# A change to a kernel

A Trainium2 kernel in raw Bass. Each change is traced through the code before it is run; then its result is given, and at the end why.

## The inputs

From the reference program:

~~~python
D_MODEL = 4096
BATCH = 1
SEQ = 256
DEPTH = 1
D_MIX = D_MODEL
W_LRU = D_MIX // 2
W_ATT = D_MIX - W_LRU
LRU_BLOCKS = 16
LRU_BW = W_LRU // LRU_BLOCKS
CONV_W = 4
C_RG = 8.0
N_HEADS = 16
HEAD_DIM = W_ATT // N_HEADS
GRID_W = 64
WIN_R = 8
WIN_C = 16
EPS = 1e-6
D_IN = 2 * W_LRU + 4 * W_ATT
kernel_name = "hybrid_rglru_natten_parallel_heads"
_drawn_inputs = setup_inputs
def setup_inputs(seed: int = 0) -> dict:
    key = jax.random.key(seed)
    ks = jax.random.split(key, 20)
    nrm = jax.random.normal
    f32 = jnp.float32
    u = jax.random.uniform(ks[12], (DEPTH, 2, W_LRU), f32, 0.9, 0.999)
    a0 = u ** (1.0 / C_RG)
    return {
        "x": nrm(ks[0], (BATCH, SEQ, D_MODEL), f32),
        "c": nrm(ks[1], (BATCH, D_MODEL), f32),
        "norm_g": 1.0 + 0.01 * nrm(ks[2], (DEPTH, D_MODEL), f32),
        "w_ada": nrm(ks[3], (DEPTH, D_MODEL, 3 * D_MODEL), f32) * (0.5 * D_MODEL ** -0.5),
        "b_ada": 0.01 * nrm(ks[4], (DEPTH, 3 * D_MODEL), f32),
        "w_in": nrm(ks[5], (DEPTH, D_MODEL, D_IN), f32) * D_MODEL ** -0.5,
        "conv_w": nrm(ks[6], (DEPTH, CONV_W, W_LRU), f32) * CONV_W ** -0.5,
        "conv_b": 0.01 * nrm(ks[7], (DEPTH, W_LRU), f32),
        "lru_wa": nrm(ks[8], (DEPTH, 2, LRU_BLOCKS, LRU_BW, LRU_BW), f32) * LRU_BW ** -0.5,
        "lru_ba": 0.01 * nrm(ks[9], (DEPTH, 2, W_LRU), f32),
        "lru_wx": nrm(ks[10], (DEPTH, 2, LRU_BLOCKS, LRU_BW, LRU_BW), f32) * LRU_BW ** -0.5,
        "lru_bx": 0.01 * nrm(ks[11], (DEPTH, 2, W_LRU), f32),
        "lru_lambda": jnp.log(a0) - jnp.log1p(-a0),
        "rpb": 0.1 * nrm(ks[13], (DEPTH, N_HEADS, 2 * WIN_R - 1, 2 * WIN_C - 1), f32),
        "gn_lru": 1.0 + 0.01 * nrm(ks[14], (DEPTH, W_LRU), f32),
        "gn_att": 1.0 + 0.01 * nrm(ks[15], (DEPTH, W_ATT), f32),
        "w_out": nrm(ks[16], (DEPTH, D_MIX, D_MODEL), f32) * D_MIX ** -0.5,
        "final_g": 1.0 + 0.01 * nrm(ks[17], (D_MODEL,), f32),
    }
def setup_inputs(seed=0):
    import zlib
    import numpy as np
    out = dict(_drawn_inputs(seed))
    spreads = {}
    factors = {'norm_g': 8.0,
     'b_ada': 6.088,
     'conv_b': 8.0,
     'lru_wa': 3.927,
     'lru_ba': 64.0,
     'lru_bx': 64.0,
     'rpb': 7.263,
     'gn_lru': 62.898,
     'gn_att': 62.475,
     'final_g': 31.851}
    for name, (base, spread) in spreads.items():
        noise = np.random.default_rng([zlib.crc32(name.encode()), seed]).standard_normal(out[name].shape)
        drawn = base * np.exp(spread * noise) if base else spread * noise
        out[name] = __import__('jax').numpy.asarray(drawn.astype(out[name].dtype))
    for name, factor in factors.items():
        out[name] = (out[name] * factor).astype(out[name].dtype)
    return out
~~~

## The kernel

This version passes the check below. Parts that the changes do not touch are left out, as marked.

~~~python
from concourse import mybir
import concourse.bass as bass
ALU = mybir.AluOpType
ACT = mybir.ActivationFunctionType
AX = mybir.AxisListType.X
F32 = mybir.dt.float32
F32R = mybir.dt.float32r
P = 128
D = 4096
S = 256
TOK = S // P
W = 2048
D_IN = 6 * W
NB = 16
CONV_W = 4
C_RG = 8.0
NH = 16
GW = 64
ROWS = S // GW
WIN_R, WIN_C = 8, 16
NRO = 2 * ROWS - 1
RPB_W = 2 * WIN_C - 1
RO0 = WIN_R - ROWS
EPS = 1e-6
MASK = -1e30
SCALE = float(P) ** -0.5
NSB = 4
KT = D // P // NSB
SBW = KT * P
CT = 512
NT = D_IN // CT
GK = 2
GPT = KT // GK
WCH = 2
NW = 3
NG = 3
NA = 4
TPI = 3
NI = NT // TPI
API = 8
APS = NI * API
GSB = NT * GPT
NCO = D // CT
GPO = W // P // GK
GOUT = 2 * NCO * GPO
QB, KB, VB, GB, XB, GA = 8, 12, 16, 20, 0, 4
LAST = [QB, KB, VB, QB + 1, KB + 1, VB + 1, QB + 2, KB + 2, VB + 2, QB + 3, KB + 3, VB + 3,
        GB, GB + 1, GB + 2, GB + 3, 0, 1, 2, 3, GA, GA + 1, GA + 2, GA + 3]
C_C, C_NG, C_BSH, C_BSC = 0, 32, 64, 96
C_CW, C_CB, C_GNL, C_BA = 128, 192, 208, 224
C_BX, C_LAM, C_GNA = 256, 288, 320
NPAR = 336
def build(nc, x, c, norm_g, w_ada, b_ada, w_in, conv_w, conv_b, lru_wa, lru_ba, lru_wx, lru_bx,
          lru_lambda, rpb, gn_lru, gn_att, w_out, final_g, out):
    top = [(nc.sbuf_base + 31) // 32 * 32]
    def region(size):
        at = top[0]
        top[0] += (size + 31) // 32 * 32
        assert top[0] <= nc.sbuf_usable_end, top[0]
        return at
    def place(name, shape, at, dt=F32):
        return nc.alloc_sbuf_tensor_at(name, [P] + shape, dt, offset=at)
    def sem(name):
        return nc.alloc_semaphore(name)
    TB = TOK * CT * 4
    at_p = region(NT * TB)
    at_h = region(2 * KT * S * 4)
    at_h32 = region(KT * S * 4 + 32)
    at_xs = region(TOK * SBW * 4)
    at_mod = region(2 * SBW * 4)
    at_wst = region(NW * WCH * GK * CT * 4)
    at_ast = region(NA * SBW * 4)
    at_whi = region(NG * GK * CT * 4)
    at_wlo = region(NG * GK * CT * 4)
    proj = place("proj", [NT, TOK, CT], at_p)
    h_hi = place("h_hi", [KT, S], at_h, F32R)
    h_lo = place("h_lo", [KT, S], at_h + KT * S * 4, F32R)
    xs = place("xs", [TOK, SBW], at_xs)
    h32 = place("h32", [KT, S], at_h32)
    mod = place("mod", [2, SBW], at_mod)
    w_st = place("w_st", [NW, WCH, GK, CT], at_wst)
    a_st = place("a_st", [NA, SBW], at_ast)
    w_hi = place("w_hi", [NG, GK, CT], at_whi, F32R)
    w_lo = place("w_lo", [NG, GK, CT], at_wlo, F32R)
    xfull = place("xfull", [TOK, D], at_p)
    maskfill = place("maskfill", [GW * NH * NRO * GW // P], at_p + GB * TB)
    qkT = place("qkT", [2, S], at_xs)
    prob = place("prob", [2, TOK, S], at_xs + 2048)
    probT = place("probT", [2, S], at_xs + 6144)
    bias = place("bias", [2, TOK, S], at_h32)
    sig = place("sig", [TOK, CT], at_h32 + 4096)
    yB_hi = place("yB_hi", [NH, S], at_p + KB * TB, F32R)
    yB_lo = place("yB_lo", [NH, S], at_p + VB * TB, F32R)
    yA_hi = place("yA_hi", [NB, S], at_p + XB * TB, F32R)
    yA_lo = place("yA_lo", [NB, S], at_p + GA * TB, F32R)
    XPAD = S + 4
    xaT = place("xaT", [2, XPAD], at_h)
    gaS = place("gaS", [2, S], at_h + 2080)
    xc = place("xc", [2, 2, S], at_h + 4128)
    hsq = place("hsq", [2, S], at_h + 8224)
    hacc = place("hacc", [2, S], at_h + 10272)
    rv = place("rv", [2, 2, S], at_h + 12320)
    ib = place("ib", [2, 2, S], at_h + 16416)
    wa_ = place("wa_", [2, 2, S], at_h + 20512)
    fing = place("fing", [D], at_h)
    xres = place("xres", [2, TOK, CT], at_h32)
    mod2 = place("mod2", [2, SBW], at_xs)
    at_gw = region(4096)
    gate_wt = place("gate_wt", [2, 2, 2, P], at_gw)
    ident = place("ident", [P], region(512))
    ones = place("ones", [P], region(512))
    par_rows = place("par_rows", [3, P], at_gw)
    par = place("par", [NPAR], region(NPAR * 4))
    cond = place("cond", [32], region(128))
    mcols = place("mcols", [3, KT], region(96))
    coef = place("coef", [2, 32], region(256))
    tl = place("tl", [5, 32], region(640))
    st = place("st", [64], region(256))
    fss = place("fss", [TOK, NCO], region(64))
    mx = place("mx", [2, TOK], region(32))
    es = place("es", [4, TOK], region(32))
    ST_SS, ST_RT, ST_R, ST_EPS, ST_B, ST_BR, ST_A, ST_AR, ST_F, ST_FR = 0, 2, 4, 6, 8, 10, 12, 14, 16, 18
    banks = [nc.alloc_psum_tensor(f"bank{i}", [P, 512], F32) for i in range(8)]
    acc = [banks[0:2], banks[2:4], banks[4:6]]
    side = [banks[6], banks[7], banks[4], banks[5]]
    bias_img = nc.dram_tensor("bias_img", (GW, NH, NRO, GW), F32, kind="Internal").ap()
    w_landed = [sem(f"w_landed{i}") for i in range(NW)]
    a_landed = [sem(f"a_landed{i}") for i in range(NA)]
    hi_ready, lo_ready, gran_used = sem("hi_ready"), sem("lo_ready"), sem("gran_used")
    evac_done, ada_step = sem("evac_done"), sem("ada_step")
    mod_ps, mod_cols, xs_landed, xs_scaled = sem("mod_ps"), sem("mod_cols"), sem("xs_landed"), sem("xs_scaled")
    xT_ps, h32_ready, hh_ready, hl_ready = sem("xT_ps"), sem("h32_ready"), sem("hh_ready"), sem("hl_ready")
    par_landed, par_ps, par_ready, cond_ready = sem("par_landed"), sem("par_ps"), sem("par_ready"), sem("cond_ready")
    consts_ready, x_landed, rstd_ready = sem("consts_ready"), sem("x_landed"), sem("rstd_ready")
    coef_ready, eps_ready = sem("coef_ready"), sem("eps_ready")
    mask_set, mask_stored, img_stored = sem("mask_set"), sem("mask_stored"), sem("img_stored")
    bias_landed = [sem("bias_landed0"), sem("bias_landed1")]
    qkT_ps, qkT_ready, s_ps, s_ready = sem("qkT_ps"), sem("qkT_ready"), sem("s_ps"), sem("s_ready")
    p_ready, pT_ps, pT_ready, o_ps, o_ready = sem("p_ready"), sem("pT_ps"), sem("pT_ready"), sem("o_ps"), sem("o_ready")
    rinv_ready = sem("rinv_ready")
    sig_ready, z_ready, yBT_ps, yB_hi_r, yB_lo_r = sem("sig_ready"), sem("z_ready"), sem("yBT_ps"), sem("yB_hi_r"), sem("yB_lo_r")
    rB_ready, rA_ready = sem("rB_ready"), sem("rA_ready")
    xaT_ps, gaT_ps, xaT_ready, gsig_ready, gaS_ready = sem("xaT_ps"), sem("gaT_ps"), sem("xaT_ready"), sem("gsig_ready"), sem("gaS_ready")
    pad_set, xc_ready, gate_ps, ri_ready, v_ready = sem("pad_set"), sem("xc_ready"), sem("gate_ps"), sem("ri_ready"), sem("v_ready")
    gwt_landed = sem("gwt_landed")
    r_ready, m_ready, b_ready, sq_ready, scan_ready, h_ready, y_ready = sem("r_ready"), sem("m_ready"), sem("b_ready"), sem("sq_ready"), sem("scan_ready"), sem("h_ready"), sem("y_ready")
    a_ready, yA_hi_r, yA_lo_r, hacc_ready, ssA_ps = sem("a_ready"), sem("yA_hi_r"), sem("yA_lo_r"), sem("hacc_ready"), sem("ssA_ps")
    hsq_ready = sem("hsq_ready")
    gzero, gbias_landed, gate_bc_ps, gate_ready = sem("gzero"), sem("gbias_landed"), sem("gate_bc_ps"), sem("gate_ready")
    fing_landed, ixc_ready = sem("fing_landed"), sem("ixc_ready")
    xres_landed = [sem("xres_landed0"), sem("xres_landed1")]
    t3_ready, fss_ready, t4_ready, rF_ready, fin_ready, out_stored = (
        sem("t3_ready"), sem("fss_ready"), sem("t4_ready"), sem("rF_ready"), sem("fin_ready"), sem("out_stored"))
    sigc_ready, xroot_ready, lam_ready, elam_ready, fsum_ready = (
        sem("sigc_ready"), sem("xroot_ready"), sem("lam_ready"), sem("elam_ready"), sem("fsum_ready"))
    dve_step, act_step, pool_step = sem("dve_step"), sem("act_step"), sem("pool_step")
    x_v = x.rearrange("b (t p) d -> p (b t) d", p=P)
    out_v = out.rearrange("b (t p) d -> p (b t) d", p=P)
    w_in_v = w_in.rearrange("l (k p) n -> p (l k) n", p=P)
    w_ada_v = w_ada.rearrange("l (k p) n -> p (l k) n", p=P)
    w_out_v = w_out.rearrange("l (k p) n -> p (l k) n", p=P)
    b_gate = b_ada[:, 2 * D:3 * D]
    def gran_of_tile(t):
        return GPT * t
    def chunk_wait(eng, wc_slot, n):
        eng.wait_ge(w_landed[wc_slot], n)
    def proj_at(t, tok=None):
        if isinstance(t, int):
            v = proj[:, t, :, :]
        else:
            v = proj[:, bass.ds(t, 1), :, :].rearrange("p a t n -> p (a t) n")
        return v if tok is None else v[:, tok, :]
    def head(part, h, tok):
        return proj[:, part + h // 4, tok, (h % 4) * P:(h % 4 + 1) * P]
    def out_tile(o):
        return proj[:, (QB + o) if o < 4 else (GB + o - 4), :, :]
    block = nc.Block()
    with block:
        @block.sync
        def _(sp):
            def w_in_chunk(s, i, tile_col, u, half):
                base = s * NT * 2 + 2 * u + half
                n = i * (2 * TPI) + base
                k0 = s * KT + half * WCH * GK
                src = w_in_v[:, k0:k0 + WCH * GK, bass.ds(tile_col * CT, CT)]
                if not (isinstance(n, int) and n < NW):
                    sp.wait_ge(lo_ready, n * 2 - 4)
                sp.dma_start(w_st[:, base % NW, :, :, :].rearrange("p a b n -> p (a b) n"), src).then_inc(w_landed[base % NW], 16)
            def ada_dma(n0, i, q, col0):
                n = i * API + (n0 + q)
                j = i * (API // 2) + q // 2
                src = w_ada_v[:, bass.ds(j, 1), col0:col0 + SBW].rearrange("p a n -> p (a n)")
                if not (isinstance(n, int) and n < NA):
                    sp.wait_ge(ada_step, n - (NA - 1))
                sp.dma_start(a_st[:, q % NA, :], src).then_inc(a_landed[q % NA], 16)
            def ada_col(s, q):
                return (D if q % 2 == 1 else 0) + s * SBW
            for q in range(API):
                ada_dma(0, 0, q, ada_col(0, q))
# ... lines 200 to 205 left out
            def step(s, i, last):
                for n in range(2 * TPI):
                    for q in ada_with(n, last):
                        ada_dma((s + 1) * APS, i, q, ada_col(s + 1, q))
                    if not (s == 0 and isinstance(i, int) and i == 0 and n < NW):
                        w_in_chunk(s, i, i * TPI + n // 2, n // 2, n % 2)
# ... lines 212 to 217 left out
            for t in range(NT):
                for half in range(2):
# ... lines 220 to 222 left out
                    for q in gate1_with(n):
                        ada_dma(NSB * APS, q // API, q % API, 2 * D + (q % 2) * SBW)
                    w_in_chunk(s, t // TPI, LAST[t], t % TPI, half)
            for n in range(GOUT // WCH):
                tile, half = n // (GPO // WCH), n % (GPO // WCH)
                wc = NSB * NT * 2 + n
                sp.wait_ge(lo_ready, wc * 2 - 4)
                k0 = (W // P if tile < NCO else 0) + half * WCH * GK
                sp.dma_start(w_st[:, wc % NW, :, :, :].rearrange("p a b n -> p (a b) n"),
                             w_out_v[:, k0:k0 + WCH * GK, (tile % NCO) * CT:(tile % NCO + 1) * CT]).then_inc(w_landed[wc % NW], 16)
                for q in gate2_with(n):
                    cn = (NSB + 1) * APS + q
                    sp.wait_ge(ada_step, cn - (NA - 1))
                    j = q % (APS // 2)
                    col = 2 * D + (2 + q // (APS // 2)) * SBW
                    sp.dma_start(a_st[:, cn % NA, :], w_ada_v[:, j, col:col + SBW]).then_inc(a_landed[cn % NA], 16)
            for t in range(NCO):
# ... lines 240 to 243 left out
        def _(pool):
            steps = [0]
            def link(ins):
                steps[0] += 1
                ins.then_inc(pool_step, 1)
                pool.wait_ge(pool_step, steps[0])
# ... lines 250 to 257 left out
            pool.wait_ge(mask_set, 1)
            pool.dma_start(bias_img.rearrange("c h r k -> (c h r k)").rearrange("(p n) -> p n", p=P),
                           maskfill[:]).then_inc(mask_stored, 16)
            def scale_xs(s):
                pool.wait_ge(xs_landed, 16 * (s + 1))
                pool.wait_ge(rstd_ready, 1)
                for tok in range(TOK):
                    pool.tensor_scalar(xs[:, tok, :], xs[:, tok, :], st[:, ST_R + tok:ST_R + tok + 1], None,
                                       ALU.mult).then_inc(xs_scaled, 1)
            scale_xs(0)
            pool.wait_ge(mask_stored, 16)
            img = bias_img
            HALF = WIN_C // 2
            last_c = GW - WIN_C
            n_store = 0
            for ro in range(NRO):
                tab = rpb[0, :, RO0 + ro, :]
                for c0, nc_, tstep, istep, t0, k0 in (
                    (0, HALF, -1, 0, WIN_C - 1, 0),
                    (HALF, last_c + 1, 0, 1, WIN_C - 1 - HALF, 0),
                    (last_c + HALF + 1, HALF - 1, -1, 0, WIN_C - 1 - HALF - 1, last_c),
                ):
                    src = bass.AP(tensor=tab.tensor, offset=tab.offset + t0,
                                  ap=[[tab.ap[0][0], NH], [tstep, nc_], [1, WIN_C]])
                    at = img[c0, 0, ro, k0:k0 + 1]
                    dst = bass.AP(tensor=img.tensor, offset=at.offset,
                                  ap=[[NRO * GW, NH], [NH * NRO * GW + istep, nc_], [1, WIN_C]])
                    pool.dma_start(dst, src).then_inc(img_stored, 16)
                    n_store += 1
            for s in range(1, NSB):
                pool.wait_ge(xT_ps, 4 * s)
                pool.dma_start(xs[:], x_v[:, :, s * SBW:(s + 1) * SBW]).then_inc(xs_landed, 16)
                scale_xs(s)
            pool.wait_ge(mod_ps, NSB)
            pool.memset(mod[:], 0.0).then_inc(gzero, 1)
            pool.wait_ge(gzero, 1)
            pool.dma_start(mod[0:1, :, :].rearrange("p a n -> p (a n)"), b_gate[:, 0:2 * SBW]).then_inc(gbias_landed, 16)
            pool.wait_ge(img_stored, 16 * n_store)
            pool.wait_ge(hl_ready, 4 * NSB)
            for h in range(NH):
                if h >= 2:
                    pool.wait_ge(s_ready, 2 * (h - 1))
                for r in range(ROWS):
                    pool.dma_start(bias[(r % 2) * GW:(r % 2 + 1) * GW, h % 2, r // 2, :].rearrange("p (a n) -> p a n", a=ROWS),
                                   bias_img[:, h, ROWS - 1 - r:2 * ROWS - 1 - r, :]).then_inc(bias_landed[h % 2], 16)
            pool.wait_ge(gran_used, NSB * GSB)
            pool.memset(xaT[:], 0.0).then_inc(pad_set, 1)
            pool.memset(hacc[:], 0.0).then_inc(pad_set, 1)
            pool.wait_ge(pad_set, 2)
            pool.wait_ge(yB_lo_r, NH // 2)
            pool.memset(mod2[:], 0.0).then_inc(gzero, 1)
            pool.wait_ge(gzero, 2)
            pool.dma_start(mod2[0:1, :, :].rearrange("p a n -> p (a n)"), b_gate[:, 2 * SBW:4 * SBW]).then_inc(gbias_landed, 16)
            for g in range(NB // 2):
                if g >= 1:
                    pool.wait_ge(gate_ps, 2 * g)
                for k, w in enumerate((lru_wa, lru_wx)):
                    for e in range(2):
                        pool.dma_start(gate_wt[:, k, e, :, :],
                                       w[0, e, 2 * g:2 * g + 2, :, :].rearrange("n k j -> k n j")).then_inc(gwt_landed, 16)
                for e in range(2):
                    pool.wait_ge(ri_ready, 2 * g + e + 1)
                    pool.tensor_tensor(ib[:, e, :, :], ib[:, e, :, :], xc[:, g % 2, :, :], ALU.mult).then_inc(ixc_ready, 1)
                pool.wait_ge(h_ready, g + 1)
                pool.tensor_tensor(hsq[:], rv[:, 0, :, :], rv[:, 0, :, :], ALU.mult).then_inc(hsq_ready, 1)
                pool.wait_ge(hsq_ready, g + 1)
                pool.tensor_tensor(hacc[:], hacc[:], hsq[:], ALU.add).then_inc(hacc_ready, 1)
                pool.wait_ge(hacc_ready, g + 1)
            pool.wait_ge(yA_lo_r, NB // 2)
            pool.wait_ge(ssA_ps, 1)
            pool.dma_start(fing[:], final_g.rearrange("(a n) -> a n", a=1).to_broadcast([P, D])).then_inc(fing_landed, 16)
            for t in range(2):
                pool.dma_start(xres[:, t, :, :], x_v[:, :, t * CT:(t + 1) * CT]).then_inc(xres_landed[t], 16)
            for t in range(NCO):
                o = out_tile(t)
                gate = (mod if t < 4 else mod2)[:, (t % 4) // 2, (t % 2) * CT:(t % 2 + 1) * CT]
                pool.wait_ge(evac_done, NSB * NT + NCO + t + 1)
                pool.wait_ge(gate_ready, t + 1)
                for tok in range(TOK):
                    pool.tensor_tensor(o[:, tok, :], o[:, tok, :], gate, ALU.mult).then_inc(pool_step, 1)
                    steps[0] += 1
                pool.wait_ge(pool_step, steps[0])
                pool.wait_ge(xres_landed[t % 2], 16 * (t // 2 + 1))
                pool.tensor_tensor(o, o, xres[:, t % 2, :, :], ALU.add).then_inc(t3_ready, 1)
                if t + 2 < NCO:
                    pool.wait_ge(t3_ready, t + 1)
                    pool.dma_start(xres[:, t % 2, :, :], x_v[:, :, (t + 2) * CT:(t + 3) * CT]).then_inc(xres_landed[t % 2], 16)
                pool.wait_ge(fss_ready, 2 * t + 2)
                if t == 0:
                    pool.wait_ge(fing_landed, 16)
                for tok in range(TOK):
                    ins = pool.tensor_tensor(o[:, tok, :], o[:, tok, :], fing[:, t * CT:(t + 1) * CT], ALU.mult)
                ins.then_inc(t4_ready, 1)
        @block.scalar
        def _(act):
            steps = [0]
            def link(ins):
                steps[0] += 1
                ins.then_inc(act_step, 1)
                act.wait_ge(act_step, steps[0])
            def dma(dst, src):
                act.dma_start(dst, src).then_inc(par_landed, 16)
            r = par_rows
            dma(r[0:32, 0, :], c.rearrange("b (n p) -> (b n) p", p=P))
            dma(r[32:64, 0, :], norm_g.rearrange("l (n p) -> (l n) p", p=P))
            dma(r[64:128, 0, :], b_ada[:, 0:2 * D].rearrange("l (n p) -> (l n) p", p=P))
            dma(r[0:64, 1, :], conv_w.rearrange("l j (n p) -> (l j n) p", p=P))
            dma(r[64:80, 1, :], conv_b.rearrange("l (n p) -> (l n) p", p=P))
            dma(r[80:96, 1, :], gn_lru.rearrange("l (n p) -> (l n) p", p=P))
            dma(r[96:128, 1, :], lru_ba.rearrange("l e (n p) -> (l e n) p", p=P))
            dma(r[0:32, 2, :], lru_bx.rearrange("l e (n p) -> (l e n) p", p=P))
            dma(r[32:64, 2, :], lru_lambda.rearrange("l e (n p) -> (l e n) p", p=P))
            dma(r[64:80, 2, :], gn_att.rearrange("l (n p) -> (l n) p", p=P))
            act.wait_ge(par_ps, 1)
# ... lines 372 to 383 left out
            def split_hi(gr, slot_chunk, n_chunk, which, slot_gr, wait_used):
                if which == 0:
                    act.wait_ge(w_landed[slot_chunk], n_chunk)
                if wait_used:
                    act.wait_ge(gran_used, gr - (NG - 1))
                act.copy(w_hi[:, slot_gr, :, :], w_st[:, slot_chunk, which, :, :]).then_inc(hi_ready, 1)
            def split_h(s, g):
                if s > 0:
                    act.wait_ge(gran_used, s * GSB - GPT + g + 1)
                act.wait_ge(h32_ready, 4 * s + g + 1)
                act.copy(h_hi[:, 2 * g:2 * g + 2, :], h32[:, 2 * g:2 * g + 2, :]).then_inc(hh_ready, 1)
# ... lines 395 to 409 left out
            def copy_qkT(h):
                act.wait_ge(qkT_ps, h + 1)
                if h >= 1:
                    act.wait_ge(s_ps, h)
                act.copy(qkT[:].rearrange("p a n -> p (a n)"), side[2][:]).then_inc(qkT_ready, 1)
            def exps(h):
                act.wait_ge(s_ready, 2 * h + 2)
                for tok in range(TOK):
                    act.activation(prob[:, h % 2, tok, :], prob[:, h % 2, tok, :], ACT.Exp,
                                   bias=mx[:, h % 2, tok:tok + 1], accum_out=es[:, h % 4, tok:tok + 1]).then_inc(p_ready, 1)
            def copy_probT(h):
                act.wait_ge(pT_ps, h + 1)
                act.wait_ge(o_ps, h) if h >= 1 else None
                act.copy(probT[:].rearrange("p a n -> p (a n)"), side[0][:]).then_inc(pT_ready, 1)
            def scale_o(h):
                act.wait_ge(o_ps, h + 1)
                act.wait_ge(rinv_ready, h + 1)
                for tok in range(TOK):
                    ins = act.activation(head(QB, h, tok), side[1][:, tok * P:(tok + 1) * P], ACT.Copy,
                                         scale=es[:, h % 4, tok:tok + 1])
                ins.then_inc(o_ready, 1)
            def gate_sig(t):
                if t >= 1:
                    act.wait_ge(z_ready, t)
                act.activation(sig[:], proj[:, GB + t, :, :], ACT.Sigmoid).then_inc(sig_ready, 1)
            def norm_B():
                act.wait_ge(o_ready, NH)
                for tok in range(TOK):
                    link(act.activation(proj[:, VB:VB + 4, tok, :], proj[:, QB:QB + 4, tok, :], ACT.Square,
                                        accum_out=st[:, ST_B + tok:ST_B + tok + 1]))
                act.activation(st[:, ST_BR:ST_BR + 2], st[:, ST_B:ST_B + 2], ACT.Sqrt,
                               bias=st[:, ST_EPS:ST_EPS + 1], scale=1.0 / W).then_inc(rB_ready, 1)
            def yB_upper(r):
                act.wait_ge(yBT_ps, r + 1)
                for k in range(2):
                    n = 2 * r + k
                    ins = act.activation(yB_hi[:, n, :], side[2 + r % 2][:, k * S:(k + 1) * S], ACT.Copy,
                                         scale=par[:, C_GNA + n:C_GNA + n + 1])
                ins.then_inc(yB_hi_r, 1)
# ... lines 449 to 471 left out
            def lru_transposed(g):
                act.wait_ge(xaT_ps, g + 1)
                if g == 0:
                    act.wait_ge(pad_set, 2)
                else:
                    act.wait_ge(xc_ready, g)
                act.copy(xaT[:, :, 2:2 + S], side[0][:].rearrange("p (k n) -> p k n", k=2)).then_inc(xaT_ready, 1)
            def lru_gate_sigmoid(g):
                act.wait_ge(gaT_ps, g + 1)
                if g > 0:
                    act.wait_ge(y_ready, g)
                act.activation(gaS[:], side[2][:].rearrange("p (k n) -> p k n", k=2), ACT.Sigmoid).then_inc(gsig_ready, 1)
            def lru_sigmoids(g, e):
                act.wait_ge(gate_ps, 2 * g + e + 1)
                if g >= 1:
                    act.wait_ge(yA_lo_r, g)
                    act.wait_ge(hsq_ready, g)
                for k in range(2):
                    n = e * NB + 2 * g + k
                    act.activation(rv[:, e, k, :], side[(0, 3)[e]][:, k * S:(k + 1) * S], ACT.Sigmoid,
                                   bias=par[:, C_BA + n:C_BA + n + 1]).then_inc(r_ready, 1)
# ... lines 493 to 495 left out
            def lru_decay(g):
                act.wait_ge(r_ready, 4 * g + 4)
                act.wait_ge(coef_ready, 2)
                for e in range(2):
                    for k in range(2):
                        n = e * NB + 2 * g + k
                        act.activation(wa_[:, e, k, :], rv[:, e, k, :], ACT.Exp, scale=coef[:, 1, n:n + 1])
                        ins = act.activation(rv[:, e, k, :], rv[:, e, k, :], ACT.Tanh, scale=coef[:, 0, n:n + 1])
                ins.then_inc(v_ready, 1)
            def lru_root(g):
                act.wait_ge(m_ready, g + 1)
                act.activation(rv[:], rv[:], ACT.Sqrt).then_inc(sq_ready, 1)
            def yA_upper(g):
                act.wait_ge(y_ready, g + 1)
                if g % 2 == 0:
                    act.wait_ge(gaT_ps, g + 2)
                act.copy(yA_hi[:, 2 * g:2 * g + 2, :], rv[:, 1, :, :]).then_inc(yA_hi_r, 1)
            def norm_A():
                act.wait_ge(ssA_ps, 1)
                act.activation(st[:, ST_AR:ST_AR + 2], side[0][:, 0:2], ACT.Sqrt,
                               bias=st[:, ST_EPS:ST_EPS + 1], scale=1.0 / W).then_inc(rA_ready, 1)
            def gate_copy(n):
                act.wait_ge(gate_bc_ps, n + 1)
                m = mod if n < 4 else mod2
                act.copy(m[:, (n % 4) // 2, (n % 2) * CT:(n % 2 + 1) * CT], side[1 + n % 3][:]).then_inc(gate_ready, 1)
            def squares(t):
                act.wait_ge(t3_ready, t + 1)
                for tok in range(TOK):
                    if t + tok > 0:
                        act.wait_ge(fss_ready, 2 * t + tok)
                    act.activation(side[0][:], out_tile(t)[:, tok, :], ACT.Square,
                                   accum_out=fss[:, tok, t:t + 1]).then_inc(fss_ready, 1)
            for g in range(GOUT):
                for n in range(NB // 2):
                    k = g - LRU_STEP * n
                    if k == 3:
# ... lines 532 to 556 left out
        def _(dve):
            steps = [0]
            def link(ins):
                steps[0] += 1
                ins.then_inc(dve_step, 1)
                dve.wait_ge(dve_step, steps[0])
# ... lines 563 to 565 left out
            lam = par[:, C_LAM:C_LAM + 32]
            dve.scalar_tensor_tensor(out=tl[:, 0, :], in0=lam, scalar=-1.0, in1=lam, op0=ALU.mult, op1=ALU.max).then_inc(lam_ready, 1)
            def ada(n, slot, n_land, acc_t, which, cnd, first, back):
                dve.wait_ge(a_landed[slot], n_land)
                if first:
                    dve.tensor_scalar(acc_t[:, which, :], a_st[:, slot, :], cnd, None, ALU.mult).then_inc(ada_step, 1)
                    return
                dve.wait_ge(ada_step, n - (back - 1))
                dve.scalar_tensor_tensor(out=acc_t[:, which, :], in0=a_st[:, slot, :], scalar=cnd,
                                         in1=acc_t[:, which, :], op0=ALU.mult, op1=ALU.add).then_inc(ada_step, 1)
            def ada_in(s, i, q):
                n = i * API + (s * APS + q)
                j = i * (API // 2) + q // 2
                first = isinstance(i, int) and i == 0 and q < 2
                if first and s > 0:
                    dve.wait_ge(mod_ps, s)
                cnd = cond[:, j:j + 1] if isinstance(j, int) else cond[:, bass.ds(j, 1)]
                ada(n, q % NA, (i * (API // NA) + ((s * APS + q) // NA + 1)) * 16, mod, 1 - q % 2, cnd, first, 2)
            def split_lo(gr, slot_chunk, which, slot_gr):
                dve.wait_ge(hi_ready, gr + 1)
                dve.tensor_tensor(w_lo[:, slot_gr, :, :], w_st[:, slot_chunk, which, :, :],
                                  w_hi[:, slot_gr, :, :].bitcast(F32), ALU.subtract).then_inc(lo_ready, 1)
            def split_h(s, g):
                dve.wait_ge(hh_ready, 4 * s + g + 1)
                dve.tensor_tensor(h_lo[:, 2 * g:2 * g + 2, :], h32[:, 2 * g:2 * g + 2, :],
                                  h_hi[:, 2 * g:2 * g + 2, :].bitcast(F32), ALU.subtract).then_inc(hl_ready, 1)
            def evac(s, t, tile, buf):
                n = t + s * NT
                dve.wait_ge(gran_used, n * GPT + GPT)
                if s > 0:
                    dve.wait_ge(evac_done, n - (NT - 1) if s < NSB - 1 else NT * (NSB - 1))
                for tok in range(TOK):
                    if s == 0:
                        ins = dve.tensor_copy(proj_at(tile, tok), acc[buf][tok][:])
                    else:
                        ins = dve.tensor_tensor(proj_at(tile, tok), proj_at(tile, tok), acc[buf][tok][:], ALU.add)
                ins.then_inc(evac_done, 1)
            def mod_columns(s):
                dve.wait_ge(mod_ps, s + 1)
                b0 = s * KT
                link(dve.tensor_tensor(mcols[:, 2, :], side[0][:, 0:KT], par[:, C_BSC + b0:C_BSC + b0 + KT], ALU.add))
                dve.tensor_tensor(mcols[:, 1, :], side[0][:, KT:2 * KT], par[:, C_BSH + b0:C_BSH + b0 + KT], ALU.add).then_inc(mod_cols, 1)
                dve.scalar_tensor_tensor(out=mcols[:, 0, :], in0=mcols[:, 2, :], scalar=1.0,
                                         in1=par[:, C_NG + b0:C_NG + b0 + KT], op0=ALU.add, op1=ALU.mult).then_inc(mod_cols, 1)
                dve.wait_ge(mod_cols, 2 * s + 2)
            def modulate(s, r):
                dve.wait_ge(xT_ps, 4 * s + r + 1)
                if r == 0 and s > 0:
                    dve.wait_ge(hl_ready, 4 * s)
                for k in range(2):
                    n = 2 * r + k
                    ins = dve.tensor_scalar(h32[:, n, :], side[(r + 1) % 2][:, k * S:(k + 1) * S],
                                            mcols[:, 0, n:n + 1], mcols[:, 1, n:n + 1], ALU.mult, ALU.add)
                ins.then_inc(h32_ready, 1)
# ... lines 620 to 635 left out
            link(dve.scalar_tensor_tensor(out=pl, in0=pl, scalar=1.0, in1=sr, op0=ALU.add, op1=ALU.mult))
            link(dve.tensor_scalar(s2, lam, -1.0, 0.0, ALU.mult, ALU.max))
            link(dve.scalar_tensor_tensor(out=pl, in0=pl, scalar=2.0, in1=s2, op0=ALU.mult, op1=ALU.add))
            dve.tensor_scalar(coef[:, 0, :], pl, C_RG / 2, None, ALU.mult).then_inc(coef_ready, 1)
# ... lines 640 to 643 left out
            def step(s, i, first, last):
                for u in range(TPI):
# ... lines 646 to 662 left out
                    if first and u == 0:
                        if s == 0:
                            dve.wait_ge(rstd_ready, 1)
                            dve.wait_ge(mask_stored, 16)
                        else:
                            evac(s - 1, NT - 1, NT - 1, (NT - 1) % 3)
                    else:
                        evac(s, i * TPI + (u - 1), i * TPI + (u - 1), (u - 1) % 3)
            for s in range(NSB - 1):
# ... lines 672 to 675 left out
            def add_bias(h):
                dve.wait_ge(s_ps, h + 1)
                dve.wait_ge(bias_landed[h % 2], 16 * ROWS * (h // 2 + 1))
                if h >= 2:
                    dve.wait_ge(pT_ps, h - 1)
                dve.scalar_tensor_tensor(out=prob[:, h % 2, :, :], in0=side[3][:].rearrange("p (t n) -> p t n", t=TOK),
                                         scalar=SCALE, in1=bias[:, h % 2, :, :], op0=ALU.mult, op1=ALU.add).then_inc(s_ready, 1)
                dve.wait_ge(s_ready, 2 * h + 1)
                link(dve.tensor_reduce(mx[:, h % 2, :], prob[:, h % 2, :, :], AX, ALU.max))
                dve.tensor_scalar(mx[:, h % 2, :], mx[:, h % 2, :], -1.0, None, ALU.mult).then_inc(s_ready, 1)
            def rinv(h):
                dve.wait_ge(p_ready, 2 * h + 2)
                dve.reciprocal(es[:, h % 4, :], es[:, h % 4, :]).then_inc(rinv_ready, 1)
            def gate_z(t):
                dve.wait_ge(sig_ready, t + 1)
                link(dve.tensor_tensor(sig[:], sig[:], proj[:, GB + t, :, :], ALU.mult))
                dve.tensor_tensor(proj[:, GB + t, :, :], sig[:], proj[:, QB + t, :, :], ALU.mult).then_inc(z_ready, 1)
            def yB_lower(r):
                dve.wait_ge(yB_hi_r, r + 1)
                for k in range(2):
                    n = 2 * r + k
                    ins = dve.scalar_tensor_tensor(out=yB_lo[:, n, :], in0=side[2 + r % 2][:, k * S:(k + 1) * S],
                                                   scalar=par[:, C_GNA + n:C_GNA + n + 1],
                                                   in1=yB_hi[:, n, :].bitcast(F32), op0=ALU.mult, op1=ALU.subtract)
                ins.then_inc(yB_lo_r, 1)
            s = NSB - 1
            for g in range(GSB):
# ... lines 703 to 708 left out
                for q in half_of(gate1_with(g // 2), g % 2):
                    if q < 2:
                        dve.wait_ge(gbias_landed, 16)
                    ada(NSB * APS + q, q % NA, ((NSB * APS + q) // NA + 1) * 16, mod, q % 2, cond[:, q // 2:q // 2 + 1], False, 2)
                for h in range(NH):
                    if g == add_bias_at(h):
# ... lines 715 to 724 left out
                if g % GPT == GPT - 1:
                    if t == 0:
                        evac(s - 1, NT - 1, NT - 1, (NT - 1) % 3)
                    else:
                        evac(s, t - 1, LAST[t - 1], (t - 1) % 2)
            def convolve(g, k):
# ... lines 731 to 734 left out
                for j in range(CONV_W):
                    n = C_CW + j * NB + b
                    src = xaT[:, k, j:j + S]
                    if j == 0:
                        ins = dve.tensor_scalar(xc[:, g % 2, k, :], src, par[:, n:n + 1], par[:, C_CB + b:C_CB + b + 1],
                                                ALU.mult, ALU.add)
                    else:
                        ins = dve.scalar_tensor_tensor(out=xc[:, g % 2, k, :], in0=src, scalar=par[:, n:n + 1],
                                                       in1=xc[:, g % 2, k, :], op0=ALU.mult, op1=ALU.add)
                    if j < CONV_W - 1:
                        link(ins)
                if k == 1:
                    ins.then_inc(xc_ready, 1)
            def gate_silu(g):
                dve.wait_ge(gsig_ready, g + 1)
                dve.tensor_tensor(gaS[:], gaS[:], side[2][:].rearrange("p (k n) -> p k n", k=2), ALU.mult).then_inc(gaS_ready, 1)
            def flat(t):
                return t[:].rearrange("p e k n -> p (e k n)")
            def decay(g):
                dve.wait_ge(v_ready, g + 1)
                dve.wait_ge(ixc_ready, 2 * g + 2)
                dve.scalar_tensor_tensor(out=flat(ib), in0=flat(wa_), scalar=1.0, in1=flat(ib), op0=ALU.add,
                                         op1=ALU.mult).then_inc(b_ready, 1)
                dve.scalar_tensor_tensor(out=flat(wa_), in0=flat(wa_), scalar=1.0, in1=flat(rv), op0=ALU.add,
                                         op1=ALU.mult).then_inc(m_ready, 1)
            def inputs(g):
                dve.wait_ge(m_ready, g + 1)
                dve.tensor_scalar(wa_[:], wa_[:], -1.0, 1.0, ALU.mult, ALU.add).then_inc(a_ready, 1)
                dve.wait_ge(sq_ready, g + 1)
                dve.wait_ge(b_ready, 2 * g + 1)
                dve.tensor_tensor(ib[:], ib[:], rv[:], ALU.mult).then_inc(b_ready, 1)
            def scans(g):
                dve.wait_ge(b_ready, 2 * g + 2)
                dve.wait_ge(a_ready, g + 1)
                for k in range(2):
                    dve.tensor_tensor_scan(rv[:, 0, k, :], wa_[:, 0, k, :], ib[:, 0, k, :], 0.0, ALU.mult, ALU.add).then_inc(scan_ready, 1)
                    dve.tensor_tensor_scan(rv[:, 1, k, ::-1], wa_[:, 1, k, ::-1], ib[:, 1, k, ::-1], 0.0,
                                           ALU.mult, ALU.add).then_inc(scan_ready, 1)
                dve.wait_ge(scan_ready, 4 * g + 4)
                dve.tensor_tensor(rv[:, 0, :, :], rv[:, 0, :, :], rv[:, 1, :, :], ALU.add).then_inc(h_ready, 1)
            def gated(g):
                dve.wait_ge(h_ready, g + 1)
                dve.wait_ge(gaS_ready, g + 1)
                for k in range(2):
                    b = 2 * g + k
                    ins = dve.scalar_tensor_tensor(out=rv[:, 1, k, :], in0=rv[:, 0, k, :],
                                                   scalar=par[:, C_GNL + b:C_GNL + b + 1], in1=gaS[:, k, :],
                                                   op0=ALU.mult, op1=ALU.mult)
                ins.then_inc(y_ready, 1)
            def yA_lower(g):
                dve.wait_ge(yA_hi_r, g + 1)
                dve.tensor_tensor(yA_lo[:, 2 * g:2 * g + 2, :], rv[:, 1, :, :],
                                  yA_hi[:, 2 * g:2 * g + 2, :].bitcast(F32), ALU.subtract).then_inc(yA_lo_r, 1)
            def evac_out(o):
# ... lines 789 to 799 left out
                for tok in range(TOK):
                    if o < NCO:
                        ins = dve.tensor_scalar(t[:, tok, :], acc[o % 2][tok][:], st[:, ST_BR + tok:ST_BR + tok + 1], None, ALU.mult)
                    else:
                        ins = dve.scalar_tensor_tensor(out=t[:, tok, :], in0=acc[o % 2][tok][:],
                                                       scalar=st[:, ST_AR + tok:ST_AR + tok + 1], in1=t[:, tok, :],
                                                       op0=ALU.mult, op1=ALU.add)
                ins.then_inc(evac_done, 1)
            for g in range(GOUT):
                for n in range(NB // 2):
                    k = g - LRU_STEP * n
                    if k in (4, 5):
# ... lines 812 to 825 left out
                for q in half_of(gate2_with(g // 2), g % 2):
                    if q == 0:
                        dve.wait_ge(gbias_landed, 32)
                    cn, j = (NSB + 1) * APS + q, q % (APS // 2)
                    ada(cn, cn % NA, (cn // NA + 1) * 16, mod2, q // (APS // 2), cond[:, j:j + 1], False, 1)
                if g == GPT - 1:
                    evac(NSB - 1, NT - 1, LAST[NT - 1], (NT - 1) % 2)
# ... lines 833 to 847 left out
        def _(pe):
# ... lines 849 to 864 left out
            def mod_sums(s):
                pe.wait_ge(ada_step, APS * (s + 1))
                if s == 0:
                    pe.wait_ge(par_ready, 1)
                else:
                    pe.wait_ge(h32_ready, 4 * s)
                for k in range(2 * KT):
                    ins = pe.matmul(side[0][:, k:k + 1], mod[:, k // KT, (k % KT) * P:(k % KT + 1) * P], ones[:, 0:1],
                                    start=True, stop=True)
                ins.then_inc(mod_ps, 1)
# ... lines 875 to 920 left out
            def scores(h):
                pe.wait_ge(qkT_ready, h + 1)
                if h >= 1:
                    pe.wait_ge(s_ready, 2 * h - 1)
                for tok in range(TOK):
                    ins = pe.matmul(side[3][:, tok * S:(tok + 1) * S], qkT[:, 0, tok * P:(tok + 1) * P], qkT[:, 1, :],
                                    start=True, stop=True)
                ins.then_inc(s_ps, 1)
            def transpose_p(h):
                pe.wait_ge(p_ready, 2 * h + 2)
                if h >= 1:
                    pe.wait_ge(pT_ready, h)
                for kt in range(2):
                    for tok in range(TOK):
                        ins = pe.transpose(side[0][:, kt * S + tok * P:kt * S + (tok + 1) * P],
                                           prob[:, h % 2, tok, kt * P:(kt + 1) * P], ident[:])
                ins.then_inc(pT_ps, 1)
            def p_times_v(h):
                pe.wait_ge(pT_ready, h + 1)
                if h >= 1:
                    pe.wait_ge(o_ready, h)
                for tok in range(TOK):
                    for kt in range(2):
                        ins = pe.matmul(side[1][:, tok * P:(tok + 1) * P], probT[:, kt, tok * P:(tok + 1) * P],
                                        head(VB, h, kt), start=(kt == 0), stop=(kt == 1))
                ins.then_inc(o_ps, 1)
            def transpose_yB(r):
                pe.wait_ge(z_ready, r // 2 + 1)
                if r == 0:
                    pe.wait_ge(s_ready, 2 * NH)
                if r >= 2:
                    pe.wait_ge(yB_lo_r, r - 1)
                for k in range(2):
                    for tok in range(TOK):
                        ins = pe.transpose(side[2 + r % 2][:, k * S + tok * P:k * S + (tok + 1) * P],
                                           head(GB, 2 * r + k, tok), ident[:])
                ins.then_inc(yBT_ps, 1)
            s = NSB - 1
            for g in range(GSB):
                t = g // GPT
                for h in range(NH):
                    if g == qk_at(h):
                        transpose_qk(h)
                    if g == scores_at(h):
                        scores(h)
                    if g == pT_at(h):
                        transpose_p(h)
                    if g == pv_at(h):
                        p_times_v(h)
                for r in range(NH // 2):
                    if g == yBT_AT + r:
                        transpose_yB(r)
                if g % GPT == 0:
                    pe.wait_ge(evac_done, s * NT + t - 1)
                if g < GPT:
                    pe.wait_ge(hl_ready, 4 * s + g + 1)
                granule(g % NG, h_hi, h_lo, GK * (g % GPT), t % 2, g % GPT == 0, g % GPT == GPT - 1, s * GSB + g)
            def transpose_lru(g, part, bank, done):
                if g == 0:
                    pe.wait_ge(evac_done, (NSB - 1) * NT + NT - 1 if part == XB else NSB * NT)
                    pe.wait_ge(yB_lo_r, NH // 2)
                    pe.wait_ge(o_ready, NH)
                elif part == XB:
                    pe.wait_ge(ri_ready, 2 * g - 1)
                else:
                    pe.wait_ge(ri_ready, 2 * g)
                for k in range(2):
                    for tok in range(TOK):
                        b = (2 * g + k) % 4
                        ins = pe.transpose(side[bank][:, k * S + tok * P:k * S + (tok + 1) * P],
                                           proj[:, part + g // 2, tok, b * P:(b + 1) * P], ident[:])
                ins.then_inc(done, 1)
            def lru_gates(g, e):
                pe.wait_ge(xc_ready, g + 1)
                pe.wait_ge(gwt_landed, 64 * (g + 1))
                if e == 0:
                    pe.wait_ge(xaT_ready, g + 1)
                    if g >= 1:
                        pe.wait_ge(ri_ready, 2 * g - 1)
                else:
                    pe.wait_ge(gaS_ready, g + 1)
                    if g >= 1:
                        pe.wait_ge(ri_ready, 2 * g)
                for k in range(2):
                    bank = side[((0, 1), (3, 2))[e][k]]
                    for n in range(2):
                        ins = pe.matmul(bank[:, n * S:(n + 1) * S], gate_wt[:, k, e, n, :], xc[:, g % 2, n, :],
                                        start=True, stop=True)
                ins.then_inc(gate_ps, 1)
            def sum_squares_A():
                pe.wait_ge(hacc_ready, NB // 2)
                pe.wait_ge(ri_ready, NB)
                for tok in range(TOK):
                    for k in range(2):
                        ins = pe.matmul(side[0][:, tok:tok + 1], hacc[:, k, tok * P:(tok + 1) * P], ones[:, 0:1],
                                        start=(k == 0), stop=(k == 1))
                ins.then_inc(ssA_ps, 1)
            def gate_broadcast(n):
                if n == 0:
                    pe.wait_ge(ada_step, (NSB + 1) * APS)
                    pe.wait_ge(ri_ready, NB)
                if n == 4:
                    pe.wait_ge(ada_step, (NSB + 1) * APS + APS // 2)
                if n == 6:
                    pe.wait_ge(ada_step, (NSB + 2) * APS)
                if n >= 3:
                    pe.wait_ge(gate_ready, n - 2)
                m = mod if n < 4 else mod2
                pe.matmul(side[1 + n % 3][:], ones[:], m[:, (n % 4) // 2, (n % 2) * CT:(n % 2 + 1) * CT],
                          start=True, stop=True).then_inc(gate_bc_ps, 1)
            for g in range(GOUT):
                for n in range(NB // 2):
                    k = g - LRU_STEP * n
                    if k == 0:
                        transpose_lru(n, XB, 0, xaT_ps)
                    if k == 6:
                        transpose_lru(n, GA, 2, gaT_ps)
                    if k in (7, 10):
                        lru_gates(n, (k - 7) // 3)
                if g == NORM_A_AT:
                    sum_squares_A()
                for n in range(NCO):
                    if g == gate_bc_at(n):
                        gate_broadcast(n)
                o, k = g // GPO, g % GPO
                if k == 0:
                    pe.wait_ge(evac_done, NSB * NT + o - 1)
                if o == 0:
                    pe.wait_ge(yB_lo_r, k + 1)
                if o == NCO:
                    pe.wait_ge(yA_lo_r, k + 1)
                up, low = (yB_hi, yB_lo) if o < NCO else (yA_hi, yA_lo)
                granule(g % NG, up, low, GK * k, o % 2, k == 0, k == GPO - 1, NSB * GSB + g)
def qk_at(h): return 3 * h + 17
def copy_qkT_at(h): return qk_at(h) + 3
def scores_at(h): return qk_at(h) + 5
def add_bias_at(h): return scores_at(h) + 3
def exps_at(h): return add_bias_at(h) + 1
def pT_at(h): return exps_at(h) + 2
def copy_probT_at(h): return pT_at(h) + 3
def pv_at(h): return copy_probT_at(h) + 1
def rinv_at(h): return pv_at(h) + 1
def scale_o_at(h): return pv_at(h) + 3
GATE_AT = scale_o_at(NH - 1) + 1
NORM_B_AT = GATE_AT + 2
yBT_AT = GATE_AT + 1
LRU_STEP = 7
NORM_A_AT = (NB // 2 - 1) * LRU_STEP + 18
def evac_at(o): return (o + 1) * GPO + 3
def gate_bc_at(n): return NCO * GPO + (10 + n if n < 4 else 41 + (n - 4) if n < 6 else 58 + (n - 6))
def ada_with(n, last):
    share = (4, 4, 0, 0, 0, 0) if last else (2, 1, 1, 2, 1, 1)
    return list(range(sum(share[:n]), sum(share[:n + 1])))
def half_of(chunks, second):
    cut = (len(chunks) + 1) // 2
    return chunks[cut:] if second else chunks[:cut]
def gate1_with(n):
    return list(range(4 * n // 3, min(4 * (n + 1) // 3, APS)))
def gate2_with(n):
    at = [min(APS, max(0, k - 4) * 3 // 4 if k < 32 else 21 + (k - 32) * 43 // 20) for k in (n, n + 1)]
    return list(range(*at))
_OUT = ((1, S, D), 'float32')
_NAMES = ['x', 'c', 'norm_g', 'w_ada', 'b_ada', 'w_in', 'conv_w', 'conv_b', 'lru_wa', 'lru_ba', 'lru_wx', 'lru_bx',
          'lru_lambda', 'rpb', 'gn_lru', 'gn_att', 'w_out', 'final_g']
def kernel(**inputs):
    import numpy as np
    import concourse.bacc as bacc
    from concourse.bass_utils import run_bass_kernel_spmd
    nc = bacc.Bacc("TRN2", target_bir_lowering=False, num_devices=1)
    arrays, args = {}, []
    for name in _NAMES:
        a = np.ascontiguousarray(inputs[name])
        arrays[f"in_{name}"] = a
        args.append(nc.dram_tensor(f"in_{name}", a.shape, mybir.dt.from_np(a.dtype), kind="ExternalInput").ap())
    out = nc.dram_tensor("out_0", _OUT[0], F32, kind="ExternalOutput").ap()
    build(nc, *args, out)
    r = run_bass_kernel_spmd(nc, [arrays], core_ids=[0])
    return r.results[0]["out_0"]
~~~

## The check

Each version is built for the chip and then run in the instruction-level simulator with its race detector on. The run must end, and the outputs must be finite and agree with the reference within bounds. A version can fail by a data race, a semaphore race, a deadlock, NaN or inf, wrong values, a read of memory that it has not written, or a refusal by the build. The simulator fills memory that was never written with NaN and refuses most reads of bytes that still belong to an earlier tile.

## Change 1, to the kernel above

~~~diff
--- before.py
+++ after.py
@@ -106,7 +106,7 @@
     xres = place("xres", [2, TOK, CT], at_h32)
     mod2 = place("mod2", [2, SBW], at_xs)
     at_gw = region(4096)
-    gate_wt = place("gate_wt", [2, 2, 2, P], at_gw)
+    gate_wt = [place("gate_wt0", [2, 2, 2, P], at_gw), place("gate_wt1", [2, 2, 2, P], at_p + (GB + 3) * TB)]
     ident = place("ident", [P], region(512))
     ones = place("ones", [P], region(512))
     par_rows = place("par_rows", [3, P], at_gw)
@@ -142,7 +142,7 @@
     rB_ready, rA_ready = sem("rB_ready"), sem("rA_ready")
     xaT_ps, gaT_ps, xaT_ready, gsig_ready, gaS_ready = sem("xaT_ps"), sem("gaT_ps"), sem("xaT_ready"), sem("gsig_ready"), sem("gaS_ready")
     pad_set, xc_ready, gate_ps, ri_ready, v_ready = sem("pad_set"), sem("xc_ready"), sem("gate_ps"), sem("ri_ready"), sem("v_ready")
-    gwt_landed = sem("gwt_landed")
+    gwt_landed = [sem("gwt_landed0"), sem("gwt_landed1")]
     r_ready, m_ready, b_ready, sq_ready, scan_ready, h_ready, y_ready = sem("r_ready"), sem("m_ready"), sem("b_ready"), sem("sq_ready"), sem("scan_ready"), sem("h_ready"), sem("y_ready")
     a_ready, yA_hi_r, yA_lo_r, hacc_ready, ssA_ps = sem("a_ready"), sem("yA_hi_r"), sem("yA_lo_r"), sem("hacc_ready"), sem("ssA_ps")
     hsq_ready = sem("hsq_ready")
@@ -308,13 +308,17 @@
             pool.memset(mod2[:], 0.0).then_inc(gzero, 1)
             pool.wait_ge(gzero, 2)
             pool.dma_start(mod2[0:1, :, :].rearrange("p a n -> p (a n)"), b_gate[:, 2 * SBW:4 * SBW]).then_inc(gbias_landed, 16)
-            for g in range(NB // 2):
-                if g >= 1:
-                    pool.wait_ge(gate_ps, 2 * g)
+            def load_gate_wt(g):
+                if g >= 2:
+                    pool.wait_ge(gate_ps, 2 * (g - 1))
                 for k, w in enumerate((lru_wa, lru_wx)):
                     for e in range(2):
-                        pool.dma_start(gate_wt[:, k, e, :, :],
-                                       w[0, e, 2 * g:2 * g + 2, :, :].rearrange("n k j -> k n j")).then_inc(gwt_landed, 16)
+                        pool.dma_start(gate_wt[g % 2][:, k, e, :, :],
+                                       w[0, e, 2 * g:2 * g + 2, :, :].rearrange("n k j -> k n j")).then_inc(gwt_landed[g % 2], 16)
+            load_gate_wt(0)
+            for g in range(NB // 2):
+                if g + 1 < NB // 2:
+                    load_gate_wt(g + 1)
                 for e in range(2):
                     pool.wait_ge(ri_ready, 2 * g + e + 1)
                     pool.tensor_tensor(ib[:, e, :, :], ib[:, e, :, :], xc[:, g % 2, :, :], ALU.mult).then_inc(ixc_ready, 1)
@@ -992,7 +996,7 @@
                 ins.then_inc(done, 1)
             def lru_gates(g, e):
                 pe.wait_ge(xc_ready, g + 1)
-                pe.wait_ge(gwt_landed, 64 * (g + 1))
+                pe.wait_ge(gwt_landed[g % 2], 64 * (g // 2 + 1))
                 if e == 0:
                     pe.wait_ge(xaT_ready, g + 1)
                     if g >= 1:
@@ -1004,7 +1008,7 @@
                 for k in range(2):
                     bank = side[((0, 1), (3, 2))[e][k]]
                     for n in range(2):
-                        ins = pe.matmul(bank[:, n * S:(n + 1) * S], gate_wt[:, k, e, n, :], xc[:, g % 2, n, :],
+                        ins = pe.matmul(bank[:, n * S:(n + 1) * S], gate_wt[g % 2][:, k, e, n, :], xc[:, g % 2, n, :],
                                         start=True, stop=True)
                 ins.then_inc(gate_ps, 1)
             def sum_squares_A():
@@ -1077,7 +1081,7 @@
 def gate1_with(n):
     return list(range(4 * n // 3, min(4 * (n + 1) // 3, APS)))
 def gate2_with(n):
-    at = [min(APS, max(0, k - 4) * 3 // 4 if k < 32 else 21 + (k - 32) * 43 // 20) for k in (n, n + 1)]
+    at = [min(APS, max(0, k - 3) * APS // (GOUT // WCH - 8)) for k in (n, n + 1)]
     return list(range(*at))
 _OUT = ((1, S, D), 'float32')
 _NAMES = ['x', 'c', 'norm_g', 'w_ada', 'b_ada', 'w_in', 'conv_w', 'conv_b', 'lru_wa', 'lru_ba', 'lru_wx', 'lru_bx',
~~~

### Trace

1. The hunks, in order.
 - `gate_wt` becomes a list. Slot 0 stays at `at_gw`; slot 1 is at `at_p + (GB + 3) * TB`.
 - `gwt_landed` becomes two semaphores.
 - Pool: `load_gate_wt(g)` writes slot g%2, waits `gate_ps` 2(g-1) from g=2, and runs one trip ahead of the `ib*xc` work.
 - PE `lru_gates`: waits `gwt_landed[g % 2]` at 64(g//2+1).
 - PE matmul: reads `gate_wt[g % 2]`.
 - `gate2_with`: new spread of the last 64 w_ada chunks. Sync and DVE use it; it touches `a_st`, `mod2`, `a_landed`, `ada_step`.

2. Bytes of slot 1. TB = 2·512·4 = 4096 and [2,2,2,128] fp32 = 4096, so slot 1 is exactly proj tile 23. No region grows. Views that cover tile 23:
 - `maskfill` (14336 B from tile 20), stored at the start;
 - proj tile 23 itself, the attention gate, later z;
 - `out_tile(7)` = GB+3 = 23.
 `xfull` ends at tile 7, `yA_hi`/`yA_lo` cover 0-7, and `yB_hi`/`yB_lo` cover 12-19. None of them meets tile 23.

3. Is tile 23 dead when load 1 is issued? `load_gate_wt(1)` has no `gate_ps` wait. Before it Pool ran `pool.wait_ge(yB_lo_r, NH // 2)`, value 8. The last z readers are `transpose_yB(6)` and `(7)`, which read `head(GB, 12..15)`. Count 8 comes from `yB_lower(7)`, which waits `yB_hi_r` 8, which waits `yBT_ps` 8, incremented by the last transpose. `gate_z(3)` and `gate_sig(3)` precede that through `z_ready` 4. That wait on 8 also releases the tile.

4. Is slot 1 finished before `out_tile(7)` is written? PE runs `lru_gates(n,1)` at g = 7n+10, so n=7 at g=59. The accumulator of o=7 is completed by granule g=63. `evac_at(7)` = 67. The head of `evac_out` is left out, so its waits are not seen. Its printed body reads `acc[o % 2][tok]`, the product of granule 63, and the forecast takes the accumulator to be awaited, as unchanged code. The Trainium skill's TensorE page says MATMULs start and complete in program order, so the end of granule 63 covers the gate matmuls at 56 and 59. The slot 1 DMAs precede those matmuls through `gwt_landed[1]`. The second visit, o=15, is later still.

5. Reuse of slots. Load 2 (slot 0) waits `gate_ps` 2, both halves of `lru_gates(0)`. Load 3 (slot 1) waits 4, load 7 waits 12, which means gates through n=5. Increments come in the order (0,0),(0,1),(1,0)…, so 2(g-1) covers group g-2, the slot's last reader. Nothing is overwritten under a reader.

6. Semaphore counts. One load is 4·16 = 64. Slot 0 sees 64,128,192,256 for g=0,2,4,6; slot 1 the same for g=1,3,5,7. The skill's DMA page warns that two DMAs in flight on one semaphore can fill each other's count. Here the wait is for the full total of all four, and load g+2 is issued only after `gate_ps` shows PE passed load g's wait. Could increments of load 3 meet PE's wait for load 1? No: that wait precedes `gate_ps` 4.

7. Cycles through Pool. At trip g the new wait is `gate_ps` 2g, inside load g+1, the same value the old code waited at trip g. Group g's weights were issued in trip g-1, so `ri_ready` 2g+1 and 2g+2 can arrive. Trip 7 loads nothing. No instruction waits on one behind it.

8. Removed order. Formerly gates(g) could not start until Pool ended trip g-1, since the load came after its `hacc_ready` wait. Which accesses leaned on that?
 - PSUM: gates(g,0) writes side[0] and side[1] after `xaT_ready` g+1 and `ri_ready` 2g-1; gates(g,1) writes side[3] and side[2] after `gaS_ready` g+1 and `ri_ready` 2g.
 - `rv`: ACT waits `yA_lo_r` g and `hsq_ready` g before `lru_sigmoids(g, e)`. These cover DVE's last read and Pool's square of `rv[:, 0]`.
 - `ib`: Pool's product (g-1) feeds `decay` by `ixc_ready`, then the scans, then `yA_lo_r` g. The ACT lines that write `ib` are partly left out; the waits above them are printed.
 - `wa_`: `lru_decay(g)` waits `r_ready` 4g+4, behind `yA_lo_r` g and so behind scans(g-1).
 - `hsq`, `hacc`: Pool alone writes them, with its own waits kept; `sum_squares_A` waits `hacc_ready` 8.

9. `xc` needs separate care: `convolve(g)` writes slot g%2, last read by gates(g-2) and Pool's product g-2. `decay(g-2)` on DVE waits `ixc_ready` 2(g-2)+2, which follows both. The head of `convolve` is left out. What PE can now start sooner, gates(g-1), reads the other slot, and gates(g) still requires `xc_ready` g+1. The early start does not delay a reader of the slot being rewritten.

10. `gate2_with` values. APS = 8·8 = 64, GOUT//WCH = 64, so at(k) = min(64, max(0,k-3)·64//56). k=3 gives 0, k=4 gives 1, k=5 gives 2, k=31 gives 32, k=58 gives 62, k=59 gives 64. Ranges telescope from 0 to 64 within n=0..63, with one or two chunks each from n=3 to n=58. Every q appears once, in order, on both Sync and DVE (`half_of` puts a single chunk in the first half). Slots cn%4 and `a_landed` targets follow cn, unchanged.

11. Earlier start: q=0 moves from n=5 (DVE g=10) to n=3 (g=6). Can DVE stall there forever? `gbias_landed` 32 needs Pool past `gran_used` 384, `pad_set` 2 and `yB_lo_r` 8. `convolve(0)` is driven by k in (4,5), and its xaT data requires `pad_set` 2 and, through `transpose_lru`, `yB_lo_r` 8. So Pool needs nothing from DVE beyond that point. `mod2` is zeroed, then loaded, both before the count of 32.

12. Sync/DVE cycle. At n, Sync waits `ada_step` cn-3, so chunk q-4 must be done. Two consecutive n carry at most 3 chunks, so q-4 belongs to n-2 or earlier, DVE g ≤ 2n-3, whose weight chunks are already issued. That holds at n=58 too: q=63 needs q=59, from n=55 or 56.

13. Deadlines. `gate_broadcast(4)` at PE g=105 needs `ada_step` 352, supplied at n=30 (g ≤ 61). `gate_broadcast(6)` at g=122 needs 384, supplied at n=58, DVE g=117. By then DVE has needed only evac 13 (g=115, granule 111); evac 14 comes at g=123. PE is not required past 122. ACT's copies over `mod2[:, 0]` touch the half finished at 352, while DVE adds into `mod2[:, 1]`.

14. Weighing. No printed line gives a fault. The riskiest access is the DMA into tile 23, opened by `yB_lo_r` 8 and ended before granule 63 feeds `out_tile(7)`. The remaining doubt sits in the omitted heads of `evac_out` and `convolve`. The forecast is that the version runs to its end with correct values.

Verdict before the run: it passes the check (chance of passing: 90 in 100).

### Result

The version passed the check.

## Why change 1 passed

A near version failed with a semaphore race:

~~~text
SemaphoreRace: PE (I-9535) waits for semaphore $161 gwt_landed >= 64, which can be met by Pool (I-1519) (incremented it to 16), Pool (I-1520) (incremented it to 32), Pool (I-1521) (incremented it to 48), Pool (I-1522) (incremented it to 64) and also by Pool (I-1523) (incremented it to 80), Pool (I-1524) (incremented it to 96), Pool (I-1525) (incremented it to 112), Pool (I-1526) (incremented it to 128): on hardware the wait may pass after either.
~~~

From that version to this one:

~~~diff
--- before.py
+++ after.py
@@ -143,5 +143,5 @@
     xaT_ps, gaT_ps, xaT_ready, gsig_ready, gaS_ready = sem("xaT_ps"), sem("gaT_ps"), sem("xaT_ready"), sem("gsig_ready"), sem("gaS_ready")
     pad_set, xc_ready, gate_ps, ri_ready, v_ready = sem("pad_set"), sem("xc_ready"), sem("gate_ps"), sem("ri_ready"), sem("v_ready")
-    gwt_landed = sem("gwt_landed")
+    gwt_landed = [sem("gwt_landed0"), sem("gwt_landed1")]
     r_ready, m_ready, b_ready, sq_ready, scan_ready, h_ready, y_ready = sem("r_ready"), sem("m_ready"), sem("b_ready"), sem("sq_ready"), sem("scan_ready"), sem("h_ready"), sem("y_ready")
     a_ready, yA_hi_r, yA_lo_r, hacc_ready, ssA_ps = sem("a_ready"), sem("yA_hi_r"), sem("yA_lo_r"), sem("hacc_ready"), sem("ssA_ps")
@@ -315,5 +315,5 @@
                     for e in range(2):
                         pool.dma_start(gate_wt[g % 2][:, k, e, :, :],
-                                       w[0, e, 2 * g:2 * g + 2, :, :].rearrange("n k j -> k n j")).then_inc(gwt_landed, 16)
+                                       w[0, e, 2 * g:2 * g + 2, :, :].rearrange("n k j -> k n j")).then_inc(gwt_landed[g % 2], 16)
             load_gate_wt(0)
             for g in range(NB // 2):
@@ -997,5 +997,5 @@
             def lru_gates(g, e):
                 pe.wait_ge(xc_ready, g + 1)
-                pe.wait_ge(gwt_landed, 64 * (g + 1))
+                pe.wait_ge(gwt_landed[g % 2], 64 * (g // 2 + 1))
                 if e == 0:
                     pe.wait_ge(xaT_ready, g + 1)
@@ -1082,5 +1082,5 @@
     return list(range(4 * n // 3, min(4 * (n + 1) // 3, APS)))
 def gate2_with(n):
-    at = [min(APS, max(0, k - 4) * 3 // 4 if k < 32 else 21 + (k - 32) * 43 // 20) for k in (n, n + 1)]
+    at = [min(APS, max(0, k - 3) * APS // (GOUT // WCH - 8)) for k in (n, n + 1)]
     return list(range(*at))
 _OUT = ((1, S, D), 'float32')
~~~

The change issues `load_gate_wt(1)` with no `gate_ps` wait, so it can be in flight together with load 0. The fragile place is therefore PE's wait for the weights. `then_inc(gwt_landed[g % 2], 16)` with `pe.wait_ge(gwt_landed[g % 2], 64 * (g // 2 + 1))` keeps it right. Each semaphore counts one slot, four DMAs make 64, and load g+2 waits `gate_ps` 2(g+1). PE signals that only after passing load g's wait.

The near version kept one `gwt_landed`. Its message says PE (I-9535) waits for 64, which Pool I-1519 to I-1522 can meet (16 to 64), and also I-1523 to I-1526 (80 to 128). Those are two groups of four, matching loads 0 and 1. The DMA page of the Trainium skill gives the ground: each DMA's increments come from engines that finish independently, and two DMAs in flight on one semaphore can fill each other's count. The message applies that rule. In the original kernel, `pool.wait_ge(gate_ps, 2 * g)` before each reload protected the single semaphore.

The other half is tile 23, freed by `pool.wait_ge(yB_lo_r, NH // 2)`, with all z reads behind it. `gate2_with` also differs, but the message does not involve it.

The trace in hindsight. The forecast was right. Step 6 decided it: 64 per load, a full-total wait per slot, and load g+2 behind PE's earlier wait. Step 3 closed the reuse of tile 23. Recounted: `gate2_with` covers 0 to 64 from n=3 to n=58; q=31 falls at n=30, and q=63 at n=58, DVE g=117 at the latest; `evac_at(13)` is 115 and `evac_at(14)` 123; slot 1's last matmuls are at g=59, before granule 63. Step 12 left q=59 at "n=55 or 56"; it is n=55. Step 4 rested on the unseen head of `evac_out`, step 9 on that of `convolve`, and step 8 partly on unprinted writes of `ib`. The pass settles those doubts for the check only; the chip was not run.

To carry over. When a DMA load is moved one trip ahead into a second buffer, check that each slot has its own semaphore, or that a load sharing one is either counted in the wait's total or ordered after the earlier load's increments or after the wait for them, that the wait is for the full total of the loads it counts, and that its next load waits for the reader that passed the previous count. Check also that the borrowed bytes are dead before the first load and free again before their next writer.
